# A change to a kernel

A Trainium2 kernel in Tile. Each change is traced through the code before it is run; then its result is given, and at the end why.

## The inputs

From the reference program:

~~~python
D_MODEL = 1024
BATCH = 1
SEQ = 512
DEPTH = 2
GRID_W = 64
CTX_LEN = 256
ROPE_BASE = 10000.0
LN_EPS = 1e-6
RMS_EPS = 1e-6
RET_HEADS = 4
RET_HEAD_DIM = 128
RET_WIDTH = RET_HEADS * RET_HEAD_DIM
RET_CHUNK = 128
MLA_HEADS = 4
MLA_Q_RANK = 384
MLA_KV_RANK = 256
MLA_NOPE = 128
MLA_ROPE = 64
MLA_V = 128
MLA_WIDTH = MLA_HEADS * MLA_V
ATTN_BLOCK = 128
LRU_WIDTH = 512
LRU_BLOCKS = 8
LRU_BLOCK = LRU_WIDTH // LRU_BLOCKS
LRU_C = 8.0
LRU_CONV = 4
SSD_HEADS = 8
SSD_HEAD_DIM = 64
SSD_WIDTH = SSD_HEADS * SSD_HEAD_DIM
SSD_GROUPS = 2
SSD_STATE = 128
SSD_CONV = 4
SSD_CHUNK = 128
SSD_XBC = SSD_WIDTH + 2 * SSD_GROUPS * SSD_STATE
N_BRANCH = 4
BRANCH_WIDTH = 512
D_FF = 2816
FFN_CONV = 3
DEEPNORM_ALPHA = (2 * DEPTH) ** 0.25
DEEPNORM_BETA = (8 * DEPTH) ** -0.25
IN_SPLITS = (N_BRANCH * D_MODEL, RET_WIDTH, RET_WIDTH, RET_WIDTH, RET_WIDTH, MLA_Q_RANK, MLA_KV_RANK, MLA_ROPE, LRU_WIDTH, LRU_WIDTH, SSD_WIDTH, SSD_XBC, 2 * SSD_HEADS)
IN_WIDTH = sum(IN_SPLITS)
~~~

The reference program's inputs, by name, type and shape:

~~~text
x: float32 [1, 512, 1024]
c: float32 [1, 1024]
ctx: float32 [1, 256, 1024]
c_ctx: float32 [1024]
ada_w: float32 [2, 1024, 6144]
ada_b: float32 [2, 6144]
w_in: float32 [2, 1024, 9424]
ret_decay: float32 [2, 2, 4]
ret_gn_w: float32 [2, 512]
ret_gn_b: float32 [2, 512]
mla_q_norm: float32 [2, 384]
mla_w_uq: float32 [2, 384, 768]
mla_kv_norm: float32 [2, 256]
mla_w_ukv: float32 [2, 256, 1024]
lru_conv_w: float32 [2, 4, 512]
lru_conv_b: float32 [2, 512]
lru_gate_w: float32 [2, 2, 2, 8, 64, 64]
lru_gate_b: float32 [2, 2, 2, 512]
lru_lambda: float32 [2, 2, 512]
ssd_conv_w: float32 [2, 4, 1024]
ssd_conv_b: float32 [2, 1024]
ssd_dt_bias: float32 [2, 2, 8]
ssd_a_log: float32 [2, 2, 8]
ssd_d: float32 [2, 8]
ssd_norm_w: float32 [2, 512]
w_branch: float32 [2, 4, 512, 1024]
w_out: float32 [2, 1024, 1024]
ln1_w: float32 [2, 1024]
ln1_b: float32 [2, 1024]
ffn_w_up: float32 [2, 1024, 5632]
ffn_conv_w: float32 [2, 3, 5632]
ffn_conv_b: float32 [2, 5632]
ffn_w_down: float32 [2, 2816, 1024]
ln2_w: float32 [2, 1024]
ln2_b: float32 [2, 1024]
~~~

## The kernel

This version passes the check below. Parts that the changes do not touch are left out, as marked.

~~~python
from contextlib import contextmanager
import numpy as np
import concourse.bass as bass
import concourse.tile as tile
from concourse import mybir
F32 = mybir.dt.float32
F32R = mybir.dt.float32r
AF = mybir.ActivationFunctionType
ALU = mybir.AluOpType
AX = mybir.AxisListType
PSUM = bass.MemoryType.PSUM
DRAM = bass.MemoryType.DRAM
P = 128
D = 1024
DEPTH = 2
SEQ = 512
CTX = 256
T = CTX + SEQ
NT = T // P
D_FF = 2816
NF = D_FF // P
LN_EPS = 1e-6
RMS_EPS = 1e-6
ALPHA = (2 * DEPTH) ** 0.25
RET_SCALE = 128 ** -0.5
MLA_SCALE = 192 ** -0.5
GELU_C = (2.0 / np.pi) ** 0.5
SEG_C = (0, CTX)
SEG_L = (CTX, SEQ)
MEM = (4, 4, 3, 5, 5, 4)
N_T, N_O, N_WR, N_WL, N_WH, N_V = MEM
N_SLOT = 27
F_RET = (16, 20)
F_MLAP = (10, 14)
F_MLAU = (40, 0)
F_MLAC = (0, 0)
F_SSD0 = (8, 4)
F_SSDS = (4, 0)
F_SSDH = (8, 0)
F_SSDI = (4, 4)
F_LRU = (14, 8)
N_SLOT_FF = 22
N_HALF = 9
N_EARLY = (6, 6)
PLAIN = {(0, 0): (0, 1, 2, 3, 4, 5, 6, 7), (1, 2): (3, 5, 7)}
STAG = ((0, 2), (0, 0), (3, 5))
PW = ((1, 1), (0, 0), (1, 1))
RORD = [('c', 0), ('q',), ('d', 0), ('g', 2), ('c', 1), ('k',), ('d', 1), ('v',), ('c', 2), ('g', 3), ('d', 2), ('c', 3), ('y',), ('d', 3), ('y',)]
M_LAG = (3, 4)
S_LAG = 2
F_SSDZ = (12, 40)
F_LRUP = (0, 0)
E_CONST = 80
ADA_R = 'hlhl'
ADA_T = ("rhlr", "hlrh", "lrhl", "hlhl")
FP = {0: (1, 2), 1: (0,)}
LATER = (50, 150)
O_UNIT = 90
O_PN = 100
O_PAIR = 150
O_FILL = 0
_CO = {}
_n = 0
for _name, _w in (("ident", 128), ("mu", 128), ("ml", 128), ("col", 2), ("sel", 10), ("cosr", 256), ("sinr", 256), ("cosm", 128), ("sinm", 128), ("posf", 128), ("posb", 128), ("rowf", 128), ("rowb", 128), ("qcos", 512), ("qsin", 512)):
    _CO[_name] = (_n, _w)
    _n += _w
NCONST = _n
N_KEPT = _CO["cosr"][0]
_PO = {}
# ... lines 70 to 73 left out
NPV = _n
NPR = 48
def trunk(tc, xin, cc, const, pv, pr, rows, ada_b, ada_w, w_in, w_uq, w_ukv, w_lg, w_br, w_out, w_up, w_dn, out):
    nc = tc.nc
    uid = [0]
    def nm(p):
        uid[0] += 1
        return f"{p}{uid[0]}"
    from contextlib import ExitStack
    with ExitStack() as ctx:
        E = ctx.enter_context
        cp = E(tc.tile_pool(name="cp", bufs=1))
        lp = E(tc.tile_pool(name="lp", bufs=1))
        sm = E(tc.tile_pool(name="sm", bufs=4))
        tp = E(tc.tile_pool(name="tp", bufs=4))
        wp = E(tc.tile_pool(name="wp", bufs=3))
        hp = E(tc.tile_pool(name="hp", bufs=16))
        cur = []
        dp = E(tc.tile_pool(name="dp", bufs=1, space=DRAM))
        pg = E(tc.tile_pool(name="pg", bufs=4, space=PSUM))
        pc = E(tc.tile_pool(name="pc", bufs=4, space=PSUM))
        act, dve, pool, pe, sy = nc.scalar, nc.vector, nc.gpsimd, nc.tensor, nc.sync
        def S(dt=F32, w=T):
            return cur[-1].tile([P, w], dt, tag="q" if w == 512 and len(cur) == 2 else "s", name=nm("s"), **({"bufs": N_HALF} if w == 512 and len(cur) == 2 else {}))
        def G():
            return pg.tile([P, 512], F32, tag="g", name=nm("g"))
        def C():
            return pc.tile([P, 512], F32, tag="c", name=nm("c"))
        def small(n, tag="sm", dt=F32):
            return sm.tile([P, n], dt, tag=tag, name=nm(tag))
        def T256(dt=F32, tag="t"):
            return tp.tile([P, 256], dt, tag=tag, name=nm("t"), bufs=N_T if tag == "t" else N_V)
        def O():
            return tp.tile([P, 512], F32, tag="o", name=nm("o"), bufs=N_O)
        def tt(o, a, b, op):
            dve.tensor_tensor(out=o, in0=a, in1=b, op=op)
        def ts(o, a, s1, op0, s2=None, op1=None):
            if s2 is None:
                dve.tensor_scalar(out=o, in0=a, scalar1=s1, scalar2=None, op0=op0)
            else:
                dve.tensor_scalar(out=o, in0=a, scalar1=s1, scalar2=s2, op0=op0, op1=op1)
        def stt(o, a, s, b, op0, op1):
            dve.scalar_tensor_tensor(out=o, in0=a, scalar=s, in1=b, op0=op0, op1=op1)
        MUL, ADD, SUB, MAX, MIN = ALU.mult, ALU.add, ALU.subtract, ALU.max, ALU.min
        @contextmanager
        def earlier(n):
            tc.cur_priority -= n
            yield
            tc.cur_priority += n
        cst = cp.tile([P, N_KEPT], F32, name="cst")
        with earlier(-E_CONST):
            sy.dma_start(out=cst, in_=const[:, 0:N_KEPT])
        def K(name):
            o, w = _CO[name]
            return cst[:, o:o + w]
        ident = K("ident")
        tab = {}
        def load_tables(names):
            o0 = _CO[names[0]][0]
            n = sum(_CO[i][1] for i in names)
            t = S() if n > 512 else S(w=512)
            sy.dma_start(out=t[:, 0:n], in_=const[:, o0:o0 + n])
            for i in names:
                o, w = _CO[i]
                tab[i] = t[:, o - o0:o - o0 + w]
                if i[:3] in ("cos", "sin"):
                    tab[i] = tab[i].rearrange("p (a o b) -> p a o b", a=4, o=1)
        nhalf = cp.tile([P, 16], F32, name="nhalf")
        dve.memset(nhalf, -0.5)
        def rpow(o, a):
            pool.tensor_tensor(out=o, in0=a, in1=nhalf[:, 0:a.shape[-1]], op=ALU.pow)
        def W4(tag, n, dt=F32R):
            return wp.tile([P, 1024], dt, tag=tag, name=nm(tag), bufs=n)
        def whole(ap, f=1024, tag="wr"):
            t = W4(tag, {"wr": N_WR, "wh": N_WH, "wl": N_WL}[tag], F32)
            sy.dma_start(out=t[:, 0:f], in_=ap[:, 0:f])
            return t
        def unit(ap, f=1024, shape=None):
            with tc.high_priority(offset=O_UNIT):
# ... lines 153 to 156 left out
                for c in range(0, f, 512):
                    e = min(f, c + 512)
                    tt(lo[:, c:e], raw[:, c:e], hi[:, c:e].bitcast(F32), SUB)
            if shape is None:
                return hi, lo
            a, b = shape
            return (hi[:, 0:f].rearrange("p (a b) -> p a b", a=a), lo[:, 0:f].rearrange("p (a b) -> p a b", a=a))
        def split(src, hi, lo):
            act.copy(hi, src)
            tt(lo, src, hi.bitcast(F32), SUB)
        def mm3(o, sh, sl, mh, ml, start, stop):
            pe.matmul(o, lhsT=sh, rhs=mh, start=start, stop=False)
            pe.matmul(o, lhsT=sh, rhs=ml, start=False, stop=False)
            pe.matmul(o, lhsT=sl, rhs=mh, start=False, stop=stop)
        def fm(wh, wl, nk, x, segs):
            res = []
            for off, n in segs:
                ps = G()
                for k in range(nk):
                    xh, xl = x[k]
                    mm3(ps[:, 0:n], wh[:, k, :], wl[:, k, :], xh[:, off:off + n], xl[:, off:off + n], k == 0, k == nk - 1)
                res.append((ps, off, n))
            return res
        def tm(units, cols, x, pairs, begun=None, nk_all=None):
            ps, k = begun or ({p: G().rearrange("p (a b) -> p a b", a=2) for p in pairs}, 0)
            nk_all = nk_all or k + sum(n for _, n in units)
            for (wh, wl), n in units:
                for kk in range(n):
                    xh, xl = x[k]
                    for p in pairs:
                        for a in range(2):
# ... lines 188 to 192 left out
                            last = k == nk_all - 1 and a == 1
                            pe.matmul(o, lhsT=sh, rhs=wkh, start=first, stop=False, skip_group_check=True)
                            pe.matmul(o, lhsT=sl, rhs=wkh, start=False, stop=False, skip_group_check=True)
                            pe.matmul(o, lhsT=sh, rhs=wkl, start=False, stop=last, skip_group_check=True)
                    k += 1
            return ps
        def log1p_of(o, u, n):
            w = S()
            d, r, s, s2, h = (w[:, i * n:(i + 1) * n] for i in range(5))
            ts(d, u, 2.0, ADD)
            dve.reciprocal(r, d)
            tt(s, u, r, MUL)
            tt(s2, s, s, MUL)
            ts(h, s2, 2.0 / 17.0, MUL, 2.0 / 15.0, ADD)
            for k in (13, 11, 9, 7, 5, 3, 1):
                tt(h, h, s2, MUL)
                ts(h, h, 2.0 / k, ADD)
            tt(o, h, s, MUL)
        def exp_negabs(o, x, n):
            stt(o, x, -1.0, x, MUL, MIN)
            act.activation(out=o, in_=o, func=AF.Exp)
        cct = cp.tile([P, 16 + 32 * DEPTH], F32, name="cct")
        sy.dma_start(out=cct, in_=cc)
        modc = [cp.tile([P, 4, 2, 8], F32, name=f"modc{l}") for l in range(DEPTH)]
        modr = [dp.tile([2, 2, 2, 512], F32, name=f"modr{l}") for l in range(DEPTH)]
        sel = cp.tile([P, 10], F32, name="sel")
        sy.dma_start(out=sel, in_=const[:, _CO["sel"][0]:_CO["sel"][0] + 10])
        MODV = {0: 0, 1: 1, 3: 2, 4: 3}
        def ada_part(l, b, tags):
            r = O()
            ps = G()
            for u in range(0, 4, 2):
                ws = [whole(ada_w[l, b, v], tag="w" + tags[v]) for v in (u, u + 1)]
                for kk in range(4):
                    k = 2 * u + kk
                    pe.matmul(ps[32 * kk:32 * kk + 32, :], lhsT=silu[:, 4 * k:4 * k + 32], rhs=ws[kk // 2][:, kk % 2 * 512:(kk % 2 + 1) * 512], start=u == 0, stop=u == 2, skip_group_check=True)
            act.copy(r, ps)
            return r
        def ada_col(l, b, src, n):
            vec, half = b // 2, b % 2
            c0 = 16 + 32 * l + 8 * MODV[vec] + 4 * half
            stt(modc[l][:, MODV[vec], :, 4 * half:4 * half + 4 * n], src, float(vec in (1, 4)), cct[:, c0:c0 + 4 * n].rearrange("p (s j) -> p s j", s=1).to_broadcast([P, 2, 4 * n]), ADD, ADD)
        def ada_store(l, b, r):
            p2 = C()
            for j in range(4):
                pe.matmul(p2[:, 2 * j:2 * j + 2], lhsT=r[:, j * P:(j + 1) * P], rhs=sel[:, 0:2], start=j == 0, stop=j == 3, skip_group_check=True)
            ada_col(l, b, p2[:, 0:8].rearrange("p (j s) -> p s j", s=2), 1)
        def ada_all(groups):
            for l, bs in groups:
                r = S(w=512)
                for u in range(4):
                    ws = [whole(ada_w[l, b, u], tag="w" + ADA_R[j]) for j, b in enumerate(bs)]
                    ps = G()
                    for k in range(2):
                        for j in range(4):
                            pe.matmul(ps[32 * j:32 * j + 32, :], lhsT=silu[:, 8 * u + 4 * k:8 * u + 4 * k + 32], rhs=ws[j][:, 512 * k:512 * k + 512], start=k == 0, stop=k == 1, skip_group_check=True)
                    if u == 0:
                        act.copy(r, ps)
                    else:
                        tt(r, r, ps, ADD)
                    yield
                if bs[0] // 2 in MODV:
                    p2 = C()
                    for q in range(4):
                        pe.matmul(p2[:, 8 * q:8 * q + 8], lhsT=r[:, q * P:(q + 1) * P], rhs=sel[:, 2:10], start=q == 0, stop=q == 3, skip_group_check=True)
                    p4 = p2[:, 0:32].rearrange("p (q j s) -> p j s q", q=4, j=4)
                    for j, b in enumerate(bs):
                        ada_col(l, b, p4[:, j], 1)
                else:
                    b2 = O()
                    for j, b in enumerate(bs):
                        sy.dma_start(out=b2[32 * j:32 * j + 32, :], in_=ada_b[l:l + 1, b * 512:(b + 1) * 512].to_broadcast([32, 512]))
                    tt(r, r, b2, ADD)
                    ts(r[0:64, :], r[0:64, :], 0.5, MUL)
                    for j, b in enumerate(bs):
                        sy.dma_start(out=modr[l][j // 2, :, j % 2, :], in_=r[32 * j:32 * j + 2, :])
        def drain(g, n=10 ** 9):
            for _ in range(n):
                if next(g, "end") == "end":
                    return
        def ln_stats(halves, eps=LN_EPS):
            st = sm.tile([P, 2, 6], F32, tag="st", name=nm("st"))
            for i, h in enumerate(halves):
                dve.bn_stats(st[:, i, :], h)
            mv = small(2, "mv")
            dve.bn_aggr(mv, st)
            rs = small(2, "rs")
            ts(rs[:, 0:1], mv[:, 1:2], eps, ADD)
            rpow(rs[:, 1:2], rs[:, 0:1])
            return mv[:, 0:1], rs[:, 1:2]
        def to_hT(l, which, pair, xh, hT, kps=(0, 1, 2, 3)):
            strm = 1 if pair == 0 else 0
            t0 = 2 * pair * P
            mc = modc[l]
            for kp in kps:
                ps = C().rearrange("p (k a b) -> p k a b", k=2, a=2)
                for k2 in range(2):
                    k = 2 * kp + k2
                    for a in range(2):
                        pe.transpose(ps[:, k2, a, :], xh[a][k // 4][:, (k % 4) * P:(k % 4 + 1) * P], ident)
                for k2 in range(2):
                    k = 2 * kp + k2
                    tmp = T256()
                    pk = ps[:, k2, :, :].rearrange("p a b -> p (a b)")
                    if k2:
                        ts(tmp, pk, mc[:, 2 * which + 1, strm, k:k + 1], MUL, mc[:, 2 * which, strm, k:k + 1], ADD)
                    else:
                        act.activation(out=tmp, in_=pk, func=AF.Identity, bias=mc[:, 2 * which, strm, k:k + 1], scale=mc[:, 2 * which + 1, strm, k:k + 1])
                    split(tmp, hT[k][0][:, t0:t0 + 256], hT[k][1][:, t0:t0 + 256])
        def new_hT():
            return [(hp.tile([P, T], F32R, tag="h", name=nm("hh")), hp.tile([P, T], F32R, tag="h", name=nm("hl"))) for _ in range(8)]
        def normalise(halves, dst, on_act=False):
            mu, rs = ln_stats(halves)
            if on_act:
                nb = small(1, "nb")
                stt(nb, mu, -1.0, rs, MUL, MUL)
            for h, d in zip(halves, dst):
                if on_act:
                    act.activation(out=d, in_=h, func=AF.Identity, bias=nb, scale=rs)
                else:
                    ts(d, h, mu, SUB, rs, MUL)
        def load_gate(l, which, s):
            bc = {}
            for h in range(2):
                bc["g", s, h] = S(w=512)
                sy.dma_start(out=bc["g", s, h], in_=modr[l][which, s, h:h + 1, :].to_broadcast([P, 512]))
            return bc
        def load_bc(l, which):
            bc = load_gate(l, which, 0)
            for i, n in enumerate("wb"):
                for h in range(2):
                    t = S(w=512)
                    sy.dma_start(out=t, in_=rows[l, 2 * which + i:2 * which + i + 1, 512 * h:512 * (h + 1)].to_broadcast([P, 512]))
                    bc[n, h] = t
            return bc
        def load_res(pair, res):
            rs = {}
            for a in range(2):
                for h in range(2):
                    r = rs[a, h] = S(w=512)
                    sy.dma_start(out=r, in_=res[2 * pair + a][:, 512 * h:512 * (h + 1)])
            return rs
        def post_norm(pair, ps, rs, bc, dst, again, wait=False):
            s = 1 if pair == 0 else 0
            o, sts = {}, {}
            with tc.high_priority(offset=O_PN):
                for a in range(2):
                    for h in range(2):
                        o[a, h] = O()
                        tt(o[a, h], ps[a][h], bc["g", s, h], MUL)
            def scaled(a):
                t = 2 * pair + a
                m = [o[a, 0], o[a, 1]]
                rs_ = None if again else sts[a][1]
                for h in range(2):
                    if again:
                        tt(m[h], m[h], bc["w", h], MUL)
                        tt(m[h], m[h], bc["b", h], ADD)
                    else:
                        stt(m[h], m[h], rs_, bc["b", h], MUL, ADD)
                    sy.dma_start(out=dst[t][:, 512 * h:512 * (h + 1)], in_=m[h])
                if again:
                    x = [S(w=512), S(w=512)]
                    normalise(m, x, True)
                    xs.append(x)
            xs = []
            for a in range(2):
                for h in range(2):
                    stt(o[a, h], rs[a, h], ALPHA, o[a, h], MUL, ADD)
                m = [o[a, 0], o[a, 1]]
                if again:
                    normalise(m, m, True)
                else:
                    sts[a] = ln_stats(m)
                    for h in range(2):
                        stt(m[h], m[h], sts[a][0], bc["w", h], SUB, MUL)
                if not wait:
                    scaled(a)
            if wait:
                for a in range(2):
                    scaled(a)
            return xs
        def pair_of(t, p, spare=False):
            with tc.high_priority(offset=100):
                if spare:
                    hi, lo = (hp.tile([P, T], F32R, tag="h", name=nm("h"))[:, 0:256] for _ in range(2))
                else:
                    hi, lo = T256(F32R, "v"), T256(F32R, "v")
                split(t[:, 2 * p * P:(2 * p + 2) * P], hi, lo)
            return [(hi[:, a * P:(a + 1) * P], lo[:, a * P:(a + 1) * P]) for a in range(2)]
        def plain_pair(t, p):
            return [(t[:, (2 * p + a) * P:(2 * p + a + 1) * P], None) for a in range(2)]
        def plain_unit(ap):
            with tc.high_priority(offset=100):
                return whole(ap), None
        def tm_wide(units, nk, xsl, last=0):
            ps = [[G(), G()] for _ in range(2)]
            def prod(k, wh, wl, x, a, h):
                xh, xl = x[a]
                cs = slice(512 * h, 512 * (h + 1))
                pe.matmul(ps[a][h], lhsT=xh, rhs=wh[:, cs], start=k == 0, stop=wl is None and k == nk - 1)
                if wl is None:
                    return
                pe.matmul(ps[a][h], lhsT=xl, rhs=wh[:, cs], start=False, stop=False)
                pe.matmul(ps[a][h], lhsT=xh, rhs=wl[:, cs], start=False, stop=k == nk - 1)
            held = []
# ... lines 399 to 410 left out
        def conv(ps, dst, wcol, bcol, taps):
            left = (taps - 1) // 2
            for p, off, n in ps:
                act.activation(out=dst[:, off:off + n], in_=p[:, 0:n], func=AF.Identity, bias=bcol, scale=wcol(left))
                for k in range(taps):
                    s = k - left
                    if s == 0:
                        continue
                    a, b = max(0, -s), n - max(0, s)
                    stt(dst[:, off + a:off + b], p[:, a + s:b + s], wcol(k), dst[:, off + a:off + b], MUL, ADD)
        def layer_prep(l):
            q = {}
            v = lp.tile([P, NPV], F32, tag="pv", name=nm("pv"))
            sy.dma_start(out=v, in_=pv[l])
            r = lp.tile([P, NPR], F32, tag="pr", name=nm("pr"))
            sy.dma_start(out=r, in_=pr[l:l + 1, :].to_broadcast([P, NPR]))
            def V(name, a=0, b=None):
                o, w = _PO[name]
                return v[:, o + a:o + (w if b is None else b)]
            q["V"] = V
            z = small(16, "z")
            dve.tensor_copy(z[:, 0:8], r[:, 0:8])
            dve.tensor_copy(z[:, 8:16], V("lam"))
            u = small(16, "z")
            exp_negabs(u, z, 16)
            lgp = small(16, "z")
            log1p_of(lgp, u, 16)
            lg = lp.tile([P, 8], F32, tag="lgr", name=nm("lgr"))
            stt(lg, z[:, 0:8], 0.0, lgp[:, 0:8], MIN, SUB)
            spv = small(16, "z")
            ts(spv[:, 0:8], z[:, 8:16], -1.0, MUL, 0.0, MAX)
            tt(spv[:, 0:8], spv[:, 0:8], lgp[:, 8:16], ADD)
            l4 = lp.tile([P, 16], F32, tag="l4", name=nm("l4"))
# ... lines 444 to 446 left out
            gb = lp.tile([P, 16], F32, tag="gb", name=nm("gb"))
# ... lines 448 to 450 left out
            gn = lp.tile([P, 8], F32, tag="gn", name=nm("gn"))
# ... lines 452 to 454 left out
            scw = lp.tile([P, 40], F32, tag="scw", name=nm("scw"))
# ... lines 456 to 458 left out
            fcg = lp.tile([P, 88], F32, tag="fcg", name=nm("fcg"))
# ... lines 460 to 463 left out
            a = lp.tile([P, 1, 16], F32, tag="sa", name=nm("sa"))
# ... lines 465 to 469 left out
        def retention(q, W, hT, full, outs, begun=None):
            toks = list(range(NT))
            qch = toks if full else toks[2:]
            V = q["V"]
            qp = (1, 2, 0) if full else (1, 2)
            qq, kk, vv, gg = {}, {}, {}, {}
            def project(dst, h, pairs, begun=None):
                if begun:
                    W()
                us = [(unit(W(), shape=(4, 256)), 4) for _ in range(1 if begun else 2)]
                ps = tm(us, 256, hT, pairs, begun)
                for j in range(2):
                    dst[h + j] = S().rearrange("p (a b) -> p a b", a=6)
                    for p in pairs:
                        act.copy(dst[h + j][:, 2 * p:2 * p + 2, :], ps[p][:, :, j * P:(j + 1) * P])
                    if dst is not vv:
                        rope(dst[h + j])
            def rope(x3):
                m = S(w=512).rearrange("p (a c b) -> p a c b", a=4, c=2)
                x4 = x3[:, 2:6, :].rearrange("p a (c b) -> p a c b", c=2)
                sin1 = tab["sinr"][:, :, 0, :]
                tt(m[:, :, 0, :], x4[:, :, 1, :], sin1, MUL)
                tt(m[:, :, 1, :], x4[:, :, 0, :], sin1, MUL)
                tt(x4, x4, tab["cosr"].to_broadcast([P, 4, 2, 64]), MUL)
                tt(x4[:, :, 0, :], x4[:, :, 0, :], m[:, :, 0, :], SUB)
                tt(x4[:, :, 1, :], x4[:, :, 1, :], m[:, :, 1, :], ADD)
            def queries(h):
                for j in range(2):
                    wh, wl = unit(W(), shape=(8, 128))
                    x = qq[h + j] = S()
                    for ps, off, n in fm(wh, wl, 8, hT, [SEG_L] + ([SEG_C] if full else [])):
                        act.copy(x[:, off:off + n], ps[:, 0:n])
                    m = S(w=512)
                    for a, b in ((0, 64), (64, 0)):
                        sy.dma_start(out=m[a:a + 64, :], in_=x[b:b + 64, CTX:T])
                    tt(x[:, CTX:T], x[:, CTX:T], tab["qcos"], MUL)
                    tt(m, m, tab["qsin"], MUL)
                    tt(x[:, CTX:T], x[:, CTX:T], m, ADD)
            def gate(h):
                wh, wl = unit(W(), shape=(8, 128))
                gps = fm(wh, wl, 8, hT, [SEG_L] + ([SEG_C] if full else []))
                gs = gg[h] = S()
                for p, off, n in gps:
                    act.activation(out=gs[:, off:off + n], in_=p[:, 0:n], func=AF.Tanh, scale=0.5)
                    stt(gs[:, off:off + n], gs[:, off:off + n], 1.0, p[:, 0:n], ADD, MUL)
            def core(h):
                qT, k3, v3, gs = qq.pop(h), kk.pop(h), vv.pop(h), gg.pop(h)
# ... lines 517 to 533 left out
                tt(qb[:, qo:].rearrange("p (a b) -> p a b", a=nq), qTv, qd[1][:, h:h + 1, 0, :].to_broadcast([P, nq, P]), MUL)
                st = {}
                def states():
                    for d, order, vs in ((0, (0, 1, 2, 3, 4, 5), vf), (1, (1, 0, 5, 4, 3, 2), vb)):
                        sd = S().rearrange("p (a b) -> p a b", a=6)
                        st[d] = sd
                        kv = None
                        for i, c in enumerate(order[:-1]):
                            if i % 4 == 0:
                                kv = C()
                            o = kv[:, (i % 4) * P:(i % 4 + 1) * P]
                            pe.matmul(o, lhsT=k3[:, c, :], rhs=vs[:, c * P:(c + 1) * P], start=True, stop=True)
                            nxt = order[i + 1]
                            if i == 0:
                                dve.tensor_copy(sd[:, nxt, :], o)
                            else:
                                stt(sd[:, nxt, :], sd[:, c, :], cd[:, 4 * d + h:4 * d + h + 1], o, MUL, ADD)
                oT = (S(F32R), S(F32R))
                mv = sm.tile([P, 6, 2], F32, tag="mvr", name=nm("mvr"))
                rs = sm.tile([P, 2, 6], F32, tag="rsr", name=nm("rsr"))
                pairs_ = (2, 4, 0) if full else (2, 4)
                g, y, ys = {}, {}, {}
                def scores(c0):
                    ps = C()
                    for c in range(2):
                        cs = slice((c0 + c) * P, (c0 + c + 1) * P)
                        pe.matmul(ps[:, c * P:(c + 1) * P], lhsT=kT[:, cs], rhs=qT[:, cs], start=True, stop=True)
                    g[c0] = T256().rearrange("p (a b) -> p a b", a=2)
                    tt(g[c0], ps[:, 0:256].rearrange("p (a b) -> p a b", a=2), dm[:, h:h + 1, :].to_broadcast([P, 2, P]), MUL)
                def sums(c0):
                    y[c0] = C()
                    for c in range(2):
# ... lines 566 to 569 left out
                        if cc_ != 0:
                            terms.append((qf[:, cs], st[0][:, cc_, :]))
                        if cc_ != 1:
                            terms.append((qb[:, cs], st[1][:, cc_, :]))
                        for i, (a, b) in enumerate(terms):
                            pe.matmul(o, lhsT=a, rhs=b, start=i == 0, stop=i == len(terms) - 1)
                        st6 = small(6, "st6")
                        dve.bn_stats(st6, o)
                        dve.bn_aggr(mv[:, cc_, :], st6)
                    ts(rs[:, 0, c0:c0 + 2], mv[:, c0:c0 + 2, 1], LN_EPS, ADD)
                    rpow(rs[:, 1, c0:c0 + 2], rs[:, 0, c0:c0 + 2])
                def norm(c0):
                    ys[c0] = T256().rearrange("p (a b) -> p a b", a=2)
                    for c in range(2):
                        cc_ = c0 + c
                        ts(ys[c0][:, c, :], y[c0][:, c * P:(c + 1) * P], mv[:, cc_, 0:1], SUB, rs[:, 1, cc_:cc_ + 1], MUL)
                def put(c0):
                    yT = C()
                    for c in range(2):
                        pe.transpose(yT[:, c * P:(c + 1) * P], ys[c0][:, c, :], ident)
                    cs = slice(c0 * P, (c0 + 2) * P)
                    t = T256()
                    act.activation(out=t, in_=yT[:, 0:256], func=AF.Identity, bias=q["gn"][:, 4 + h:5 + h], scale=q["gn"][:, h:h + 1])
                    tt(gs[:, cs], gs[:, cs], t, MUL)
                    split(gs[:, cs], oT[0][:, cs], oT[1][:, cs])
                states()
                for f in (scores, sums, norm):
                    for c0 in pairs_:
                        f(c0)
# ... lines 599 to 617 left out
            kd = lp.tile([P, 8], F32, tag="kd", name=nm("kd"))
            cd = lp.tile([P, 8], F32, tag="cd", name=nm("cd"))
            for h in range(4):
                t = T256()
                act.activation(out=t[:, 0:P], in_=tab["posf"], func=AF.Exp, scale=lg[:, h:h + 1])
                act.activation(out=t[:, P:256], in_=tab["posb"], func=AF.Exp, scale=lg[:, 4 + h:5 + h])
                stt(t[:, 0:P], t[:, 0:P], RET_SCALE, K("mu"), MUL, MUL)
                stt(t[:, P:256], t[:, P:256], RET_SCALE, K("ml"), MUL, MUL)
                tt(dm[:, h, :], t[:, 0:P], t[:, P:256], ADD)
                for d, rn in ((0, "rowf"), (1, "rowb")):
                    act.activation(out=qd[d][:, h, 0, :], in_=tab[rn], func=AF.Exp, scale=lg[:, 4 * d + h:4 * d + h + 1])
                    act.activation(out=kd[:, 4 * d + h:4 * d + h + 1], in_=K("col")[:, d:d + 1], func=AF.Exp, scale=lg[:, 4 * d + h:4 * d + h + 1])
            ts(kd, kd, RET_SCALE, MUL)
            act.activation(out=cd, in_=lg, func=AF.Exp, scale=128.0)
            if not begun:
                project(kk, 0, both)
# ... lines 634 to 652 left out
        def mla_proj(q, W, hT, full, lat, kr, dt):
            V = q["V"]
# ... lines 655 to 667 left out
            for p in (1, 2, 0):
                if p in qp:
                    act.copy(a[p][:, :, 256:384], ps[p][:, :, 0:P])
                act.copy(b[p][:, :, 256:320], ps[p][:, :, P:192])
                dve.tensor_copy(dt[:, 2 * p:2 * p + 2, :], ps[p][:, :, 192:208])
            yield 15
            us = [(unit(W(), shape=(4, 256)), 4) for _ in range(2)]
# ... lines 675 to 678 left out
            ss = sm.tile([P, 3, 12], F32, tag="ss", name=nm("ss"), bufs=1)
            dve.memset(ss, 1.0)
            for p in range(3):
                j = S(w=512)
                for t in range(2):
                    if p in qp:
                        act.activation(out=j[:, 0:384], in_=a[p][:, t, :], func=AF.Square, accum_out=ss[:, 0, 2 * p + t:2 * p + t + 1])
                    act.activation(out=j[:, 0:256], in_=b[p][:, t, 0:256], func=AF.Square, accum_out=ss[:, 0, 6 + 2 * p + t:7 + 2 * p + t])
            ts(ss[:, 1, 0:6], ss[:, 0, 0:6], 1.0 / 384, MUL, RMS_EPS, ADD)
            ts(ss[:, 1, 6:12], ss[:, 0, 6:12], 1.0 / 256, MUL, RMS_EPS, ADD)
            rpow(ss[:, 2, :], ss[:, 1, :])
            for p in range(3):
                for t in range(2):
# ... lines 692 to 696 left out
            for name, src, nk, ps_, vn in (("kv", b, 2, (1, 2, 0), "kvn"), ("q", a, 3, qp, "qn")):
                for k in range(nk):
                    hi, lo = S(F32R), S(F32R)
                    lat[name, k] = (hi, lo)
                    for grp in ((1, 2), (0,)):
                        if grp[0] not in ps_:
                            continue
                        ps = C()
                        for i, p in enumerate(grp):
                            for t in range(2):
                                j = 2 * i + t
                                pe.transpose(ps[:, j * P:(j + 1) * P], src[p][:, t, k * P:(k + 1) * P], ident)
                        n = 2 * len(grp) * P
                        o = 2 * grp[0] * P
                        act.activation(out=hi[:, o:o + n], in_=ps[:, 0:n], func=AF.Copy, scale=V(vn, k, k + 1))
                        stt(lo[:, o:o + n], ps[:, 0:n], V(vn, k, k + 1), hi[:, o:o + n].bitcast(F32), MUL, SUB)
            kh, kl = S(F32R), S(F32R)
            for p in (1, 2, 0):
# ... lines 715 to 717 left out
                if p:
                    m = T256().rearrange("p (c a o b) -> p c a o b", c=4, a=2, o=1)
                    cs, sn = tab["cosm"][:, 2 * p - 2:2 * p, 0, :], tab["sinm"][:, 2 * p - 2:2 * p, 0, :]
                    x1, x2 = src[:, :, 0:32], src[:, :, 32:64]
                    for i, (x, y) in enumerate(((x1, cs), (x2, sn), (x1, sn), (x2, cs))):
                        tt(m[:, i, :, 0, :], x, y, MUL)
                    m = [m[:, i].to_broadcast([P, 2, 2, 32]) for i in range(4)]
                    tt(z4[:, :, :, 0:32], m[0], m[1], SUB)
                    tt(z4[:, :, :, 32:64], m[2], m[3], ADD)
                else:
                    dve.tensor_copy(z4, src.rearrange("p a (o b) -> p a o b", o=1).to_broadcast([P, 2, 2, 64]))
                ps = C()
                for t in range(2):
# ... lines 731 to 877 left out
        def lru(q, W, WG, hT, full, outs):
            V = q["V"]
# ... lines 880 to 943 left out
        def ssd(q, W, hT, dt, full, outs):
            V = q["V"]
# ... lines 946 to 949 left out
            acd = dp.tile([16, T], F32, name=nm("acd"))
# ... lines 951 to 960 left out
            def running():
                ps = C()[:, 0:96].rearrange("p (c x) -> p c x", c=6)
                pe.matmul(ps[:, :, 0:8], lhsT=K("mu"), rhs=dA3[:, :, 0:8], start=True, stop=True)
                pe.matmul(ps[:, :, 8:16], lhsT=K("ml"), rhs=dA3[:, :, 8:16], start=True, stop=True)
                dve.tensor_copy(ac, ps)
                ts(nac, ps, -1.0, MUL)
            def decays():
                ps = C()[:, 0:96].rearrange("p (c x) -> p c x", c=6)
                pe.matmul(ps[:, :, 0:8], lhsT=ident[:, P - 1:P].to_broadcast([P, P]), rhs=ac[:, :, 0:8], start=True, stop=True)
                pe.matmul(ps[:, :, 8:16], lhsT=ident[:, 0:1].to_broadcast([P, P]), rhs=ac[:, :, 8:16], start=True, stop=True)
                w3 = wst.rearrange("p c x o -> p c (x o)")
                tt(w3, ps, ac, SUB)
                act.activation(out=cdec.rearrange("p c x o -> p c (x o)"), in_=ps, func=AF.Exp)
                act.activation(out=w3, in_=w3, func=AF.Exp)
                act.activation(out=eac.rearrange("p c x o -> p c (x o)"), in_=ac, func=AF.Exp)
                tt(w3, w3, dt2, MUL)
            def turn_a():
                acT = S()[0:16, :]
                for c0, cn in ((0, 3), (3, 3)):
                    ps = C()
                    for c in range(cn):
                        pe.transpose(ps[0:16, c * P:(c + 1) * P], ac[:, c0 + c, :], ident)
                    act.copy(acT[:, c0 * P:(c0 + cn) * P], ps[0:16, 0:cn * P])
                sy.dma_start(out=acd, in_=acT)
            scw = q["scw"]
            ys = []
            for g in range(2):
                def xbc(i, segs):
                    wh, wl = unit(W(), shape=(8, 128))
                    ps = fm(wh, wl, 8, hT, segs)
                    u, t = S(), S()
                    conv(ps, u, lambda k: scw[:, 8 * k + i:8 * k + i + 1], scw[:, 32 + i:33 + i], 4)
                    sl = slice(segs[0][0], T)
                    act.activation(out=t[:, sl], in_=u[:, sl], func=AF.Tanh)
                    stt(u[:, sl], t[:, sl], 1.0, u[:, sl], ADD, MUL)
                    return u
# ... lines 997 to 1000 left out
                def turn_b():
                    for c0, cn in ((0, 4), (4, 2)):
                        ps = C()
                        for c in range(cn):
                            pe.transpose(ps[:, c * P:(c + 1) * P], bT[:, (c0 + c) * P:(c0 + c + 1) * P], ident)
                        act.copy(bt[:, c0:c0 + cn, :].rearrange("p a b -> p (a b)"), ps[:, 0:cn * P])
                def scores():
                    for c0, cn in ((2, 4),) + (((0, 2),) if full else ()):
                        ps = C()
                        for c in range(cn):
                            cs = slice((c0 + c) * P, (c0 + c + 1) * P)
                            pe.matmul(ps[:, c * P:(c + 1) * P], lhsT=bT[:, cs], rhs=cT[:, cs], start=True, stop=True)
                        for d, mk in ((0, "mu"), (1, "ml")):
                            tt(cb[d][:, c0 * P:(c0 + cn) * P].rearrange("p (a b) -> p a b", a=cn), ps[:, 0:cn * P].rearrange("p (a b) -> p a b", a=cn), K(mk).rearrange("p (o b) -> p o b", o=1).to_broadcast([P, cn, P]), MUL)
                def turn_x(i, xT):
                    for s_ in range(2):
                        ps = C()
                        for c in range(3):
                            pe.transpose(ps[:, c * P:(c + 1) * P], xT[:, (3 * s_ + c) * P:(3 * s_ + c + 1) * P], ident)
                        act.copy(xt[s_][:, :, i * P:(i + 1) * P], ps[:, 0:384].rearrange("p (a b) -> p a b", a=3))
# ... lines 1021 to 1057 left out
                def mix(hl):
                    h = 4 * g + hl
                    L = [S(), S()]
# ... lines 1061 to 1073 left out
                def within(hl):
                    h = 4 * g + hl
                    hc = slice(hl * 64, (hl + 1) * 64)
                    L = mixed.pop(hl)
                    ps = C()[:, 0:384].rearrange("p (a b) -> p a b", a=6)
                    for c in qch:
                        pe.matmul(ps[:, c, :], lhsT=L[:, c * P:(c + 1) * P], rhs=xt[c // 3][:, c % 3, hc], start=True, stop=True)
                    for s_ in range(2):
                        c0 = max(3 * s_, qch[0])
                        a_, b_ = c0 - 3 * s_, 3
                        stt(y[s_][:, a_:b_, hc], xt[s_][:, a_:b_, hc], q["dskip"][:, h:h + 1], ps[:, c0:3 * s_ + 3, :], MUL, ADD)
# ... lines 1085 to 1103 left out
            ss = sm.tile([P, 4, 6], F32, tag="ssz", name=nm("ssz"), bufs=1)
# ... lines 1105 to 1140 left out
        def merge(WG, WB, hT, bo, acc, first, last, full):
# ... lines 1142 to 1144 left out
            for f in range(8):
# ... lines 1146 to 1156 left out
                if first:
                    acc.append(dp.tile([P, T], F32, name=nm("acc")))
# ... lines 1159 to 1167 left out
        def phase(n):
            cur[:] = [None] * (n - 1) + [None]
            cm = tc.tile_pool(name=nm("ph"), bufs=(N_SLOT, N_SLOT_FF)[n - 1], reuse_waits="tile")
            cur[-1] = cm.__enter__()
            return cm
# ... lines 1173 to 1175 left out
        def first_pair(pair):
            xs = []
            for a in range(2):
                hs = []
                for h in range(2):
                    t = S(w=512)
                    sy.dma_start(out=t, in_=res[2 * pair + a][:, 512 * h:512 * (h + 1)])
                    hs.append(t)
                normalise(hs, hs)
                xs.append(hs)
            return xs
        silu = cp.tile([P, 60], F32, name="silu")
# ... lines 1188 to 1215 left out
        for l in range(DEPTH):
# ... lines 1217 to 1219 left out
            def W():
                wi[0] += 1
                return w_in[l, wi[0] - 1]
            def WGate(b):
                return lambda f: w_in[l, 42 + 8 * b + f]
            def WBr(b):
                return lambda u: w_br[l, b, u]
# ... lines 1227 to 1244 left out
            def queue(b, o, first=False, last=False):
                fill.append(merge(WGate(b), WBr(b), hT, o, acc, first, last, full))
            ro, mo, so, lo_, lat, kr = [], [], [], [], {}, []
            dt = lp.tile([P, 6, 16], F32, tag="dt", name=nm("dt"))
# ... lines 1249 to 1267 left out
            def up_part(u, ps, o, off, n, first):
                wh, wl = unit(w_up[l, u], shape=(8, 128))
                for k in range(8):
                    xh, xl = (x[:, off:off + n] for x in hT2[k])
                    d = ps[:, o:o + n]
                    pe.matmul(d, lhsT=wh[:, k, :], rhs=xh, start=first and k == 0, stop=False, skip_group_check=True)
                    pe.matmul(d, lhsT=wh[:, k, :], rhs=xl, start=False, stop=False, skip_group_check=True)
                    pe.matmul(d, lhsT=wl[:, k, :], rhs=xh, start=False, stop=k == 7, skip_group_check=True)
            def begin_up():
                for u in range(N_EARLY[l]):
                    ps = early[u] = G() if u < 4 else C()
                    up_part(u, ps, 0, CTX, SEQ if full else 256, True)
            for p in pairs:
                if p == 0:
                    bc.update(load_gate(l, 0, 1))
                for a in range(2):
                    mid[2 * p + a] = dp.tile([P, D], F32, name=nm("mid"))
# ... lines 1285 to 1294 left out
            V = prep["V"]
# ... lines 1296 to 1334 left out
            for p in pairs:
                if p == 0:
                    bc.update(load_gate(l, 1, 1))
                for a in range(2):
                    t = 2 * p + a
                    new[t] = dp.tile([P, D], F32, name=nm("new")) if full else out[(t - 2) * P:(t - 1) * P, :]
# ... lines 1341 to 1351 left out
def _tables():
    f = np.float32
    c = np.zeros((P, NCONST), f)
    def put(name, a):
        o, w = _CO[name]
        c[:a.shape[0], o:o + w] = a
# ... lines 1358 to 1377 left out
    put("sel", np.concatenate([np.tile(np.eye(32, 2, dtype=f), (4, 1)), np.eye(P, dtype=f)[:, i % 32 < 2]], 1))
    return c
def _pack(inputs):
    a = {k: np.asarray(v) for k, v in inputs.items()}
    L = DEPTH
    r = {}
    def kt(w, cols):
        w = w[:, cols]
        return w.reshape(w.shape[0] // P, P, -1).transpose(1, 0, 2)
    def fl(x):
        return np.ascontiguousarray(x).reshape(P, -1)
    def pad(x):
        o = np.zeros((P, 1024), np.float32)
        o[:, :x.shape[1]] = x
        return o
# ... lines 1393 to 1397 left out
    def col(x):
        return np.moveaxis(x.reshape(*x.shape[:-1], -1, P), -1, 0).reshape(P, -1)
# ... lines 1400 to 1407 left out
        def fmu(c0):
            us.append(fl(kt(wi, ar(c0, c0 + P))))
        def tmu(cols):
            m = kt(wi, cols)
            for u in range(2):
                us.append(pad(fl(m[:, 4 * u:4 * u + 4])))
# ... lines 1414 to 1465 left out
_ORDER = ["xin", "cc", "const", "pv", "pr", "rows", "ada_b", "ada_w", "w_in", "w_uq", "w_ukv", "w_lg", "w_br", "w_out", "w_up", "w_dn"]
def kernel(**inputs):
# ... lines 1468 to 1472 left out
    for name in _ORDER:
        x = np.ascontiguousarray(packed[name])
        arrays[f"in_{name}_dram"] = x
        args.append(nc.dram_tensor(f"in_{name}_dram", x.shape, mybir.dt.from_np(x.dtype), kind="ExternalInput").ap())
    args.append(nc.dram_tensor("out_0_dram", (SEQ, D), F32, kind="ExternalOutput").ap())
# ... lines 1478 to 1482 left out
~~~

## The check

Each version is built for the chip and then run in the instruction-level simulator with its race detector on. The run must end, and the outputs must be finite and agree with the reference within bounds. A version can fail by a data race, a semaphore race, a deadlock, NaN or inf, wrong values, a read of memory that it has not written, or a refusal by the build. The simulator fills memory that was never written with NaN and refuses most reads of bytes that still belong to an earlier tile. Tile gives a tile its slot at its first write; tiles of one tag take their slots in the order in which the code first writes them, while other ready work may be reordered; a deadlock over slots is found when the kernel is built.

## Change 1, to the kernel above

~~~diff
--- before.py
+++ after.py
@@ -112,8 +112,8 @@
                 dve.tensor_scalar(out=o, in0=a, scalar1=s1, scalar2=None, op0=op0)
             else:
                 dve.tensor_scalar(out=o, in0=a, scalar1=s1, scalar2=s2, op0=op0, op1=op1)
-        def stt(o, a, s, b, op0, op1):
-            dve.scalar_tensor_tensor(out=o, in0=a, scalar=s, in1=b, op0=op0, op1=op1)
+        def stt(o, a, s, b, op0, op1, total=None):
+            dve.scalar_tensor_tensor(out=o, in0=a, scalar=s, in1=b, op0=op0, op1=op1, accum_out=total)
         MUL, ADD, SUB, MAX, MIN = ALU.mult, ALU.add, ALU.subtract, ALU.max, ALU.min
         @contextmanager
         def earlier(n):
@@ -280,6 +280,22 @@
             ts(rs[:, 0:1], mv[:, 1:2], eps, ADD)
             rpow(rs[:, 1:2], rs[:, 0:1])
             return mv[:, 0:1], rs[:, 1:2]
+        def ln_sums(halves, sums, junk, eps=LN_EPS):
+            mv = small(2, "mv")
+            tt(mv[:, 0:1], sums[0], sums[1], ADD)
+            ts(mv[:, 0:1], mv[:, 0:1], 1.0 / D, MUL)
+            ts(mv[:, 1:2], mv[:, 0:1], -1.0, MUL)
+            sq = small(2, "sq")
+            for i, (h, j) in enumerate(zip(halves, junk)):
+                act.activation(out=j, in_=h, func=AF.Square, bias=mv[:, 1:2], accum_out=sq[:, i:i + 1])
+            return mv[:, 0:1], sq, eps
+        def ln_rstd(st):
+            mu, sq, eps = st
+            rs = small(2, "rs")
+            tt(rs[:, 0:1], sq[:, 0:1], sq[:, 1:2], ADD)
+            ts(rs[:, 0:1], rs[:, 0:1], 1.0 / D, MUL, eps, ADD)
+            rpow(rs[:, 1:2], rs[:, 0:1])
+            return rs[:, 1:2]
         def to_hT(l, which, pair, xh, hT, kps=(0, 1, 2, 3)):
             strm = 1 if pair == 0 else 0
             t0 = 2 * pair * P
@@ -343,29 +359,29 @@
             def scaled(a):
                 t = 2 * pair + a
                 m = [o[a, 0], o[a, 1]]
-                rs_ = None if again else sts[a][1]
+                rs_ = ln_rstd(sts[a])
+                sums = small(2, "s1")
                 for h in range(2):
-                    if again:
-                        tt(m[h], m[h], bc["w", h], MUL)
-                        tt(m[h], m[h], bc["b", h], ADD)
-                    else:
-                        stt(m[h], m[h], rs_, bc["b", h], MUL, ADD)
+                    stt(m[h], m[h], rs_, bc["b", h], MUL, ADD, sums[:, h:h + 1] if again else None)
                     sy.dma_start(out=dst[t][:, 512 * h:512 * (h + 1)], in_=m[h])
                 if again:
                     x = [S(w=512), S(w=512)]
-                    normalise(m, x, True)
+                    st = ln_sums(m, (sums[:, 0:1], sums[:, 1:2]), x)
+                    r2 = ln_rstd(st)
+                    nb = small(1, "nb")
+                    stt(nb, st[0], -1.0, r2, MUL, MUL)
+                    for h in range(2):
+                        act.activation(out=x[h], in_=m[h], func=AF.Identity, bias=nb, scale=r2)
                     xs.append(x)
             xs = []
             for a in range(2):
+                sums = small(2, "s0")
                 for h in range(2):
-                    stt(o[a, h], rs[a, h], ALPHA, o[a, h], MUL, ADD)
+                    stt(o[a, h], rs[a, h], ALPHA, o[a, h], MUL, ADD, sums[:, h:h + 1])
                 m = [o[a, 0], o[a, 1]]
-                if again:
-                    normalise(m, m, True)
-                else:
-                    sts[a] = ln_stats(m)
-                    for h in range(2):
-                        stt(m[h], m[h], sts[a][0], bc["w", h], SUB, MUL)
+                sts[a] = ln_sums(m, (sums[:, 0:1], sums[:, 1:2]), [rs[a, 0], rs[a, 1]])
+                for h in range(2):
+                    stt(m[h], m[h], sts[a][0], bc["w", h], SUB, MUL)
                 if not wait:
                     scaled(a)
             if wait:
~~~

### Trace

1. Hunks in order.
 - `stt` gains `total=None`, passed as `accum_out`.
 - `ln_sums` and `ln_rstd` are new. They use the `sm` tags "mv", "rs" and a new "sq", each [P,2] with 4 slots. A Square goes into `junk`.
 - `post_norm.scaled` uses `ln_rstd(sts[a])`, a new tag "s1", and a second statistic with `x` as junk. It then runs an Identity activation into `x[h]`.
 - The first loop of `post_norm` uses a new tag "s0", with `rs[a, 0]` and `rs[a, 1]` as junk. Both kinds of call now take the path `(m - mu) * w`, then `* rstd + b`.

 No PSUM bank, hand-written semaphore or DRAM index changes.

2. The other callers of `stt`. They pass six arguments, so `accum_out=None` goes through. `conv`, `exp_negabs`, `ada_col` and the rest keep their meaning if the builder treats None as absent, which is the usual meaning of an optional output. When `again` is false, the call in `scaled` passes None as well.

3. Is the sum the right one? `stt(o[a, h], rs[a, h], ALPHA, o[a, h], MUL, ADD, sums[:, h:h + 1])` has final result ALPHA·r + gated branch, and the accumulator sums that final value over 512 columns. With h=0 it writes `sums` column 0, and with h=1 column 1. `tt(mv[:, 0:1], sums[0], sums[1], ADD)` adds two [P,1] columns and `ts` scales by 1/1024, which gives the mean over 1024. All is fp32, so no low-precision accumulation arises. The operands start at partition 0, so the two SBUF tensor inputs lie in one quadrant. In-place `o` with equal access patterns is what the old line did.

4. Does the accumulator need a cleared destination? `sums` and `sq` have no memset. For the ACT accumulator, the printed `mla_proj` does `dve.memset(ss, 1.0)` and then writes `accum_out=ss[:, 0, ...]`, dividing by 384 with no correction for a one. That fits an accumulator that overwrites, with the memset serving the columns skipped when `p` is not in `qp`. For VectorE, the Trainium skill's page on Vector instructions describes an accumulator output as a main instruction and then an accumulator read that writes the destination. A write rather than a read-modify-write follows, so no unwritten bytes are read.

5. The variance. `ts(mv[:, 1:2], mv[:, 0:1], -1.0, MUL)` makes −mu. `act.activation(out=j, in_=h, func=AF.Square, bias=mv[:, 1:2], accum_out=sq[:, i:i + 1])` computes (h − mu)² with default scale 1, as ScalarE evaluates func(scale·in + bias). The [P,1] bias is a pointer operand like the `bias=nb` of `normalise`. `ln_rstd` adds two columns, multiplies by 1/1024, adds 1e-6, and takes the power −0.5 on GpSimd from SBUF. bn_aggr gave the population variance and this gives the same. The sum is centred, so there is no cancellation.

6. Algebra of the reordered normalisation. Old `again` path: ((m − mu)·rstd)·w + b. New: `stt(m[h], m[h], sts[a][0], bc["w", h], SUB, MUL)` and then `stt(m[h], m[h], rs_, bc["b", h], MUL, ADD, ...)`, the same up to fp32 rounding. The second sum is taken over the final m including b, which is what the second norm needs. `nb` = −mu2·r2 and Identity with scale r2 give (m − mu2)·r2. Values close.

7. Is the residual overwritten while needed? For a=0, junk is `rs[0,0]` and `rs[0,1]`. Both `stt` reads of them come earlier in the code, for h=0 and h=1, and a=1 reads `rs[1,*]` only. Square depends on `sums` from both `stt`s, so the write also follows by data. Tile tracks the WAR across VectorE and ScalarE. `load_res` makes fresh tiles per call, and `post_norm` does not read `rs` after its first loop. The call sites are left out, and no printed line reuses `rs`.

8. Slots of "s"/"q". The residual slots are now held until Square rather than until the `stt`. In the second phase "q" has 9 slots. Six for `bc` and four for `rs` make ten, so `rs[1,1]` may wait for `rs[0,0]`. Square for a=0 needs `o[0,*]`, "mv", "sq" and "s0", and none of these needs `rs[1,1]`. So the slot comes free and no cycle forms. For `x`, the first write is now Square, still ahead of the Identity and in the same code order as before. Its Square reads m, already finished.

9. Slots of `sm` with `wait` true. First loop: "s0" 2, "mv" 2, "sq" 2. Then `scaled(0)`: "rs" 1, "s1" 1, third "mv", third "sq", second "rs", "nb". `scaled(1)`: fourth "mv", fourth "sq", third and fourth "rs". Four slots cover one call even with no early release, and the next pair's first "mv" waits only for the first `stt` with SUB. `wait` false has fewer live. No waiting on a later allocation.

10. `sums = small(2, "s1")` when `again` is false is never accessed. A tile takes its slot at its first write, so this one takes none. Nothing reads it.

11. Same-engine dependences. The `tt` reading `sums` directly follows the VectorE accumulator, and a read straight after it would be stale without a wait. Here the column is a declared output of a traced instruction and Tile emits that wait. `sq` goes ScalarE to VectorE, and `rs` goes VectorE to GpSimd to VectorE or ScalarE, as `rpow` users did. `x[h]` Square then Identity is WAW on ScalarE, also tracked.

12. Space. Three new tags, each 4 slots at 32 bytes after padding, add 384 bytes per partition; no old tag disappears in print. Large pools in the second phase: wp 13·4096 = 53248, hp 16·3072 = 49152, tp 16384, phase 22·3072 + 9·2048 = 86016, sum 204800. Printed cp is about 2800. Of roughly 212992 usable, about 5.4 KB stay for `lp` and `sm`. The value of NPV and some `sm` tiles are left out, so the total cannot be formed. The growth is small, but the margin is unseen.

13. Names. `sts` is filled for both kinds of call before `scaled(a)`. `sums` in `scaled` is local there. `ln_rstd` returns only the [P,1] column, and `st[0]` is the mean. `D`, `AF` and `tt` exist.

14. Weighing. The riskiest new access is Square writing into the residual tiles. It closes on `stt(o[a, h], rs[a, h], ALPHA, ...)` being their last printed reader. What remains open is 384 bytes of space and the builder's handling of the VectorE accumulator output. Nothing printed leads to a failure, so a pass is forecast.

Verdict before the run: it passes the check (chance of passing: 80 in 100).

### Result

The version deadlocked.

~~~text
DeadlockException: Deadlock detected!
Tile s2373_14916 (needed by I-14923, InstActivation from kernel.py::290) is waiting for a slot of tag 'q' of pool 'ph1871' (bufs=9); all of that tag's slots are held by s2210_14300, s2211_14302, s2212_14304, s2213_14306, s2214_14308, s2215_14310, s2361_14877, s2362_14878, s2372_14915.
Tile o2512_15508 (needed by I-15509, InstTensorTensor from kernel.py::109) is waiting for a slot of tag 'o' of pool 'tp' (bufs=4); all of that tag's slots are held by o2354_14852, o2355_14854, o2510_15504, o2511_15506.
Tile t2573_15711 (needed by I-15713, InstTensorCopy from kernel.py::165) is waiting for a slot of tag 'v' of pool 'tp' (bufs=4); all of that tag's slots are held by t2563_15665, t2564_15666, t2568_15688, t2569_15689.
Tile wh2586_15775 (needed by I-15776, InstTensorCopy from kernel.py::155) is waiting for a slot of tag 'wh' of pool 'wp' (bufs=5); all of that tag's slots are held by wh2561_15660, wh2566_15683, wh2571_15706, wh2576_15729, wh2581_15752.
Tile g2558_15656 (needed by I-15675, InstMatmult from kernel.py::409) is waiting for a slot of tag 'g' of pool 'pg' (bufs=4); all of that tag's slots are held by g2398_14996, g2399_14997, g2556_15654, g2557_15655.
Tile wr2600_15842 (needed by I-15843, InstDMACopy from kernel.py::149) is waiting for a slot of tag 'wr' of pool 'wp' (bufs=3); all of that tag's slots are held by wr2585_15773, wr2590_15796, wr2595_15819.
If the tiles on a line above must be live at the same time, raise bufs= for their tag or give some of them another tag.
  line 1494, in kernel: with tile.TileContext(nc) as tc:
~~~

## Trying a fix

The first message line has a Square (line 290) waiting for s2373 in "q", 9 slots. Counting `nm` calls through `post_norm` makes s2361 and s2362 the `x` of a=0, s2372 and s2373 the `x` of a=1; s2210 to s2215 are the six `bc` tiles. That is ten. The old `normalise` finished `x[0]` before first writing `x[1]`, so the transposes of the first halves could free s2361 and s2372. The new `ln_sums(m, ..., x)` squares into both halves before either Identity: s2372 gets its value only after s2373 has a slot. The other five lines are likely consequences; o2354 and o2355 are this call's `o[1, *]`. One repair is to delay the first write of `x[1]`; sharing `x[0]` as junk does it without another tile.

~~~diff
--- before.py
+++ after.py
@@ -367,5 +367,5 @@
                 if again:
                     x = [S(w=512), S(w=512)]
-                    st = ln_sums(m, (sums[:, 0:1], sums[:, 1:2]), x)
+                    st = ln_sums(m, (sums[:, 0:1], sums[:, 1:2]), (x[0], x[0]))
                     r2 = ln_rstd(st)
                     nb = small(1, "nb")
~~~

Both Squares now write `x[0]`, and its Identity overwrites that junk. `x[1]` is first written by its own Identity, so the first halves can be transposed and freed with nine slots, as before the change. Tile orders the repeated writes, and no space or tile is added. The residual junk remains: it needs no later "q" slot. Left over are the unseen callers, the accumulator outputs and a fault that the deadlock may have hidden. Chance of passing: 86 in 100.

The patched version passed the check.

The pass confirms that delaying the first write of `x[1]` ends the deadlock and that no second fault was behind it in this check; the patched version was not run on a chip. The patch cures the fault and keeps both new statistics. The two Squares now write one tile in turn, both on ScalarE. The residual junk needs no mending: the loads have already written those tiles.

## Why change 1 failed

The rule that decides the case is the check's own: a tile takes its slot at its first write. A Square that writes only junk therefore claims a slot as firmly as the Identity that writes the result.

Ten tiles fitted nine slots before the change because the halves were consumed in stages. In `to_hT`, `kps` 0 and 1 read only half 0 of each row tile, through `xh[a][k // 4]`, and `normalise` finished half 0 without touching half 1. The lines that call `to_hT` after `post_norm` are left out, so this staging is inferred from the two functions and from the pass of the patched version.

On a chip. The build stops while the instructions are being ordered, so no program exists and nothing reaches a chip.

The trace in hindsight. Step 8 went wrong. It counted six `bc` plus four `rs`, then closed `x` with "still ahead of the Identity and in the same code order as before". The order of allocation was unchanged, but only the Square's input `m` was checked, not what the Identity that finishes each half now waits for. The same sum, six plus four `x` tiles, also exceeds nine.

The line that shows the wait is `tt(rs[:, 0:1], sq[:, 0:1], sq[:, 1:2], ADD)`: no half can be finished before the Square of each half has run. So step 14's "Nothing printed leads to a failure" was false, and its list of open points left out the slots of tag "q".

Step 9 worked the `wait` true order; the tile ids of the failing call fit `wait` false. Its `sm` count is not contradicted by the message, which names no `sm` tag. Its statement that the next pair's first "mv" waits only for the first `stt` with SUB was false: the Squares read `mv[:, 1:2]` as their bias, and both `stt`s with SUB read the mean, so the slot waits for all of them. Step 7 holds: the patched version still squares into the residual tiles and passes.

To carry over. When a tile that will hold a result is first used as scratch for a reduction feeding that result, recount its tag's slots with every scratch write live before any result is finished, and check whether earlier halves could be released without them.
